# A change to a kernel

A Trainium2 kernel in raw Bass. Each change is traced through the code before it is run; then its result is given, and at the end why.

## The inputs

From the reference program:

~~~python
D_MODEL = 1024
BATCH = 1
SEQ = 512
DEPTH = 2
N_HEADS = 16
N_KV_HEADS = 2
HEAD_DIM = 64
GROUP = N_HEADS // N_KV_HEADS
ROT_DIM = HEAD_DIM // 4
ROPE_THETA = 500000.0
WINDOW = 128
BLOCK = 128
CONV_CH = D_MODEL // 2
CONV_WIDTH = 31
D_FF = -(-(8 * D_MODEL) // (3 * 256)) * 256
EPS = 1e-6
Q_W = N_HEADS * HEAD_DIM
KV_W = N_KV_HEADS * HEAD_DIM
IN_W = Q_W + 2 * KV_W + 2 * CONV_CH + 2 * D_MODEL
SPLITS = tuple(int(s) for s in np.cumsum([Q_W, KV_W, KV_W, CONV_CH, CONV_CH, D_MODEL])[:])
DEPTH_2 = 1
CHUNK = 128
RET_HEADS = 4
RET_DK = 128
RET_DV = 256
RET_QK_W = RET_HEADS * RET_DK
RET_V_W = RET_HEADS * RET_DV
SGU_GROUPS = 4
SGU_W = 1024
SGU_GW = SGU_W // SGU_GROUPS
D_FF_2 = 2816
CONV_W = 3
ROPE_BASE = 10000.0
IN_SPLITS = (RET_QK_W, RET_QK_W, RET_V_W, RET_V_W, SGU_W, SGU_W, D_MODEL, D_MODEL)
IN_W_2 = sum(IN_SPLITS)
_drawn_inputs = setup_inputs
def setup_inputs(seed=0):
    out = dict(first_inputs(seed))
    for name, value in second_inputs(seed + 1).items():
        if name != "x":
            out[name + "_2"] = value
    return out
def setup_inputs(seed=0):
    import zlib
    import numpy as np
    out = dict(_drawn_inputs(seed))
    spreads = {}
    factors = {'norm_mix': 3.009,
     'q_norm': 8.0,
     'k_norm': 8.0,
     'sinks': 18.089,
     'conv_ln_g': 3.41,
     'conv_ln_b': 3.681,
     'sgu_ln_b_2': 20.338,
     'b_spatial_2': 19.359,
     'conv_b_2': 4.06,
     'sgu_ln_g_2': 5.611,
     'g_post_mix_2': 3.79,
     'g_pre_ffn_2': 3.029,
     'g_post_ffn_2': 4.334}
    for name, (base, spread) in spreads.items():
        noise = np.random.default_rng([zlib.crc32(name.encode()), seed]).standard_normal(out[name].shape)
        drawn = base * np.exp(spread * noise) if base else spread * noise
        out[name] = __import__('jax').numpy.asarray(drawn.astype(out[name].dtype))
    for name, factor in factors.items():
        out[name] = (out[name] * factor).astype(out[name].dtype)
    return out
~~~

## The kernel

This version passes the check below. Parts that the changes do not touch are left out, as marked.

~~~python
from contextlib import ExitStack, contextmanager
import itertools
import concourse.bass as bass
from concourse import mybir
import numpy as np
ALU = mybir.AluOpType
ACT = mybir.ActivationFunctionType
F32 = mybir.dt.float32
F32R = mybir.dt.float32r
P = 128
D = 1024
T = 512
KT = D // P
TB = T // P
# ... lines 15 to 18 left out
CT = CONV_CH // P
PADW = T + 32
FF = 2816
FT = FF // P
EPS = 1e-6
# ... lines 24 to 27 left out
CH = 2048
# ... lines 29 to 40 left out
S_SV, S_U, S_SGU, S_RET, S_AR, S_RO, S_OUT, S_UP, S_DOWN = 4, 4, 8, 12, 4, 4, 4, 22, 11
# ... lines 42 to 46 left out
PLAIN = tuple(range(KEPT, FT)) + tuple(range(2 * BLOCK, KEPT))
DOWN_STEPS = ((False, 0), (False, 1), (True, 0), (True, 1), (False, 2), (True, 2), (False, 3), (True, 3))
RING, N_SPOTS = 8, 7
DOWN_CHUNKS = tuple(n for blocks, _ in DOWN_STEPS for n in ((7,) if blocks else (4, 3)))
DOWN_ENDS = tuple(itertools.accumulate(DOWN_CHUNKS))
# ... lines 52 to 57 stand in the diff
C_N = 384
A_QN, A_KN, A_SINK, A_CW, A_CB, A_LG, A_LB, A_GF, A_GN = 0, 1, 2, 18, 142, 146, 150, 154, 162
A_N = 170
B_G0, B_GP, B_GF, B_GO, B_DL, B_CV = 0, 8, 16, 24, 32, 40
B_N = B_CV + 8 * FT
# ... lines 63 to 68 left out
        if sem.name not in self.counts:
# ... lines 70 to 90 left out
        self.eng, self.sem, self.base, self.n = eng, sem, 0, 0
    def up(self, by=1):
        self.n += by
        return by
    def skip(self, by=1):
        self.n += by
    def next(self, by=1):
        self.n += by
        return self.base + self.n
    def now(self, back=0):
        return self.base + (self.n - back)
def program(nc, W, X, CONST, PARL, PARS, ROPE1, ROPE2, SGT, DIST, GOUT, OUT, strides):
    with ExitStack() as ctx:
        def sb(name, shape, dt=F32):
            return ctx.enter_context(nc.sbuf_tensor(name, shape, dt))
        def phase(*tensors):
            made = []
            with ExitStack() as inner:
                for name, shape, dt in tensors:
                    made.append(inner.enter_context(nc.sbuf_tensor(name, shape, dt)))
            return made
# ... lines 112 to 117 stand in the diff
        sumh = sb("sum_hi", [P, T], F32R)
        parl = sb("parl", [P, A_N])
        pars = sb("pars", [P, B_N])
        rstd = sb("rstd", [P, T])
        ssr, sqr = phase(("sum_lo", [P, T], F32R), ("square_lo", [P, 2, T], F32R))
        ssum = sb("ssum", [P, T])
        sq = sb("sq", [P, 2, T])
        tA = sb("tA", [P, T + 2])
        tB = sb("tB", [P, T + 2])
        tC = sb("tC", [P, T])
        tD = sb("tD", [P, T])
        mx = sb("row_max", [P, 8])
# ... lines 130 to 133 left out
        rt = sb("rstd_col", [P, TB])
        mv = sb("mean_var", [P, TB, 2])
        sm = sb("small", [P, 6, 8])
# ... lines 137 to 142 stand in the diff
        xl = sb("in_lo", [P, KT, T], F32R)
        _, _, w3 = phase(("act_hi__", [P, FT, T], F32), ("act__", [P, FT - 2, T], F32), ("w_third_sum", [P, 2, CH // 4], F32))
        acth, actl = phase(("act_hi", [P, FT, T], F32R), ("act_lo", [P, FT, T], F32R))
        _, actf = phase(("act_hi_", [P, FT, T], F32R), ("act", [P, FT, T], F32))
        early = [P, 3, KT // 2, T // 2]
        erh, erl = phase(("early_hi", early, F32R), ("early_lo", early, F32R))
        _, erf = phase(("early_hi_", early, F32R), ("early", early, F32))
        (ga, y, apad, qr, _, kd, _, va, _, pr, pt, _, rope1) = phase(
# ... lines 151 to 167 left out
        _, _, _, yh, yl = phase(
            ("u_gelu_", [P, KT, T], F32), ("sv_hi_", [P, TB, D], F32), ("sv_lo_", [P, TB, D], F32),
            ("y_hi", [P, KT, T], F32R), ("y_lo", [P, KT, T], F32R))
        (msgu, og, dtab, rope2, rqh, rql, rkh, rkl, rvh, rvl, rph, rpl, rqs, rks, rqx) = phase(
# ... lines 172 to 175 left out
            ("q_turned", [P, T], F32), ("k_turned", [P, T], F32), ("q_swapped", [P, T], F32))
        _, _, dist = phase(("msgu_d", [P, KT, T], F32), ("og_d", [P, KT // 2, T], F32), ("dist", [P, 2, DWIN], F32))
# ... lines 178 to 183 stand in the diff
        mm = [psum("mm0", [P, T]), psum("mm1", [P, T])]
        sp = [psum("sp0", [P, 4, 256]), psum("sp1", [P, 4, 256])]
# ... lines 186 to 188 left out
        def sem(name):
            return ctx.enter_context(nc.semaphore(name))
# ... lines 191 to 200 left out
        s_raw = [sem("raw_loaded0"), sem("raw_loaded1")]
        s_front = [sem("front_half_loaded0"), sem("front_half_loaded1")]
        s_whi = sem("w_hi_ready")
        s_w = sem("w_ready")
        s_mm = sem("tile_ready")
        s_half = sem("half_done")
# ... lines 207 to 210 left out
        s_val = sem("vector_value")
# ... lines 212 to 217 left out
        s_sqv = sem("square_for_vector")
# ... lines 219 to 245 left out
        s_do = sem("vector_own")
# ... lines 247 to 254 left out
        s_gout = sem("output_scale_loaded")
        s_xt = sem("x_row_bank_ready")
# ... lines 257 to 266 left out
        s_a3 = [sem("third_sum_by_dma0"), sem("third_sum_by_dma1")]
        s_sm = sem("strassen_product_ready")
# ... lines 269 to 274 stand in the diff
            return og[:, 2 * hd + b // 2, b % 2 * DV:b % 2 * DV + DV]
        kv_rows = [slice(kv * HD, (kv + 1) * HD) for kv in range(2)]
        TH = T // 2
        gout = sq[:, :, :].rearrange("p a t -> p (a t)")
        up_banks = [(mm[0][:], mm[1][:]), (spf[0][:, 0:T], spf[0][:, T:2 * T])]
        four = (*up_banks[0], *up_banks[1])
# ... lines 281 to 286 stand in the diff
        ems, kt, kr, ks = (ga[:, k, :] for k in range(4, KT))
        LEAD = TAPS - 1
        def tile(t, m, lo=0, hi=T):
            if isinstance(m, int):
                return t[:, m, lo:hi]
            return t[:, bass.ds(m, 1), lo:hi].rearrange("p a t -> p (a t)")
        def col(t, c):
            return t[:, c:c + 1] if isinstance(c, int) else t[:, bass.ds(c, 1)]
        def r32(ap):
            return ap.bitcast(F32)
        HK = KT // 2
# ... lines 298 to 343 left out
        def _(e):
            L = Loops(e, "sp", strides)
            w_free, raw_q, k_in, k_turned = (L.count(s) for s in (s_w, s_qr, s_kr, s_kt))
# ... lines 347 to 357 left out
            def load(n, slot, cols=CH):
                e.wait_ge(s_w, w_free.next())
                e.dma_start(raw[:, slot, 0:cols],
                            W[bass.ds(n, 1), :, 0:cols].rearrange("a p c -> (a p) c")).then_inc(s_raw[slot], 16)
            def stage(n0, pairs, cols=(CH, CH)):
                with L.loop(0, pairs) as i:
                    for c in range(2):
                        load(n0 + i * 2 + c, c, cols[c])
# ... lines 366 to 388 left out
            with L.loop(0, DEPTH) as l:
# ... lines 390 to 418 left out
                def pair_weights(n_pair, slot, free, free_third):
                    e.wait_ge(s_so, free)
                    for cs, told in ((slice(2 * OP, CH), s_front[slot]), (slice(0, 2 * OP), s_raw[slot])):
                        e.dma_start(raw[:, slot, cs],
                                    W[bass.ds(n_pair, 1), :, cs].rearrange("a p c -> (a p) c")).then_inc(told, 16)
                    e.wait_ge(s_so, free_third)
                    e.dma_start(w3[:, slot, :], W[bass.ds(n_pair, 1), :, A21].rearrange("a p c -> (a p) c")).then_inc(s_w3[slot], 16)
                for slot in range(2):
                    e.dma_start(w3[:, slot, :],
                                W[bass.ds(n + (gate_up + slot), 1), :, A21].rearrange("a p c -> (a p) c")).then_inc(s_w3[slot], 16)
# ... lines 429 to 459 left out
            load(n + 2, 0)
            load(n + 3, 1)
            for hd in range(RH):
                for i, (to, src, told) in enumerate(((rqx, tA, s_sw), (ssum, tB, s_sk))):
                    e.wait_ge(s_mmf, DEPTH * L_MM + 8 + 8 + 8 + 16 + 2 + 4 * hd + i + 1)
                    swap_halves(to[:], src[:, 0:T], told)
                for c in range(4 + 3 * hd, 7 + 3 * hd):
# ... lines 467 to 480 stand in the diff
        @block.gpsimd
        def _(e):
# ... lines 483 to 485 left out
            guess, scale = L.count(s_qx), L.count(s_qn)
            begun = [L.count(s_w3[0]), L.count(s_w3[1])]
            raws = [L.count(s_raw[0]), L.count(s_raw[1])]
# ... lines 489 to 491 left out
            def sums_by_dma(l, p):
                a, n = p % 2, l * L_CHUNKS + GATE_UP + p
                raws[a].skip(16)
                if p < 2:
                    e.wait_ge(s_raw[a], raws[a].now())
                else:
                    e.wait_ge(s_front[a], fronts[a].next(16))
                e.dma_start(raw[:, a, A21], W[n:n + 1, :, A22].rearrange("a p c -> (a p) c"),
                            accum_op=ALU.add).then_inc(s_a1[a], 16)
                e.wait_ge(s_w3[a], begun[a].next(16))
                e.dma_start(w3[:, a, :], W[n:n + 1, :, A11].rearrange("a p c -> (a p) c"),
                            accum_op=ALU.add).then_inc(s_a3[a], 16)
            def add_squares():
                e.wait_ge(s_zs, zeroed.next())
                for k in range(KT - 1):
# ... lines 507 to 509 left out
                    e.tensor_tensor(ssum[:], ssum[:], sq[:, k % 2, :], ALU.add).then_inc(s_sum, added.up())
                sq_in.skip(1)
                added.skip(1)
            def q_scale():
# ... lines 514 to 522 left out
                e.tensor_tensor(r, r, t, ALU.mult).then_inc(s_qn, scale.up())
# ... lines 524 to 532 left out
            for l in range(0, DEPTH):
# ... lines 534 to 538 left out
                for r in raws:
# ... lines 540 to 542 left out
                for p in range(FT):
                    sums_by_dma(l, p)
# ... lines 545 to 550 stand in the diff
            whi_out, tiles, half, taken = L.count(s_whi), L.count(s_mm), L.count(s_half), L.count(s_mmf)
            raws = [L.count(s_raw[0]), L.count(s_raw[1])]
# ... lines 553 to 557 left out
            high, sums = L.count(s_sh), L.count(s_ds)
# ... lines 559 to 563 left out
            probs, sqv = L.count(s_p), L.count(s_sqv)
# ... lines 565 to 567 left out
            def prep(slot, cols=CH, after_half=False):
                e.wait_ge(s_raw[slot], raws[slot].next(16))
                if after_half:
                    e.wait_ge(s_half, half.next())
                else:
                    e.wait_ge(s_mm, tiles.now())
                e.activation(whi[:, slot, 0:cols], raw[:, slot, 0:cols], ACT.Copy).then_inc(s_whi, whi_out.up())
            def prep_out(c):
                e.wait_ge(s_raw[c % 2], raws[c % 2].next(16))
                e.wait_ge(s_mm, tiles.now())
                e.activation(wo[:, c, 0, :], raw[:, c % 2, :], ACT.Copy).then_inc(s_whi, whi_out.up())
            def prep_part(slot, cs):
                e.activation(whi[:, slot, cs], raw[:, slot, cs], ACT.Copy).then_inc(s_whi, whi_out.up())
            def inverse_root(src, dst, signal=None):
                e.activation(src, src, ACT.Ln).then_inc(s_ao, own.up())
                e.wait_ge(s_ao, own.now())
                told = signal or fn
                e.activation(dst, src, ACT.Exp, scale=-0.5).then_inc(told.sem, told.up())
            def hi(dst, src, scale=1.0):
                e.activation(dst, src, ACT.Copy, scale=scale).then_inc(s_fn, fn.up())
            def square(src, k):
                e.activation(tile(sq, k), src, ACT.Square).then_inc(s_sq, sq_out.up())
# ... lines 590 to 592 left out
            def head_root():
                e.wait_ge(s_msf, misc_taken.next())
                e.activation(ks, kt, ACT.Ln).then_inc(s_ao, own.up())
# ... lines 596 to 604 left out
            def exps(s, h):
# ... lines 606 to 609 left out
                for n in range(TB):
# ... lines 611 to 613 left out
                    last = e.activation(p, p, ACT.Exp, bias=ng[:, j:j + 1], accum_out=ls[:, j:j + 1])
                last.then_inc(s_e, ex.up())
            def normalise(h):
                e.wait_ge(s_rl, dens.next())
                for n in range(TB):
                    p = pr[:, h, n, (P if n == 0 else 0):256]
                    last = e.activation(p, p, ACT.Copy, scale=rl[:, 4 * h + n:4 * h + n + 1])
# ... lines 621 to 1064 left out
            def v_take(hd, b):
                e.wait_ge(s_mm, tiles.next())
                e.activation(values(hd, b), mm[b % 2][:, 0:DV], ACT.Copy, scale=rt[:, b:b + 1],
                             accum_out=mv[:, b, 0:1]).then_inc(s_vt, v_out.up())
# ... lines 1069 to 1149 left out
            def square_half(src, m, hs):
                e.activation(sq[:, m % 2, hs], src[:, m, hs], ACT.Square).then_inc(s_sqv, sqv.up())
# ... lines 1152 to 1154 left out
            def new_x(m, hs, dst):
                e.wait_ge(s_val, val.next())
                hi(xh[:, m, hs], x[:, m, hs], pars[:, B_GF + m:B_GF + m + 1])
                e.activation(dst, x[:, m, hs], ACT.Square).then_inc(s_sqv, sqv.up())
# ... lines 1159 to 1182 left out
            hi(sumh[:], ssum[:])
# ... lines 1184 to 1186 left out
            inverse_root(tD[:], rstd[:])
# ... lines 1188 to 1190 left out
            def gelu():
                taken.skip(2)
# ... lines 1193 to 1204 stand in the diff
                    e.activation(xr[:, b, d * T:d * T + T], bank, ACT.Copy).then_inc(s_xe, 1)
            for i in range(0, S_UP // 2 - 1):
# ... lines 1207 to 1211 left out
            act_high(FT - 2)
            for b in range(1, TB):
                x_rows(b)
# ... lines 1215 to 1233 stand in the diff
            whi_in, w_out, tiles, taken = L.count(s_whi), L.count(s_w), L.count(s_mm), L.count(s_mmf)
            misc, misc_taken, fn, val = L.count(s_ms), L.count(s_msf), L.count(s_fn), L.count(s_val)
# ... lines 1236 to 1239 left out
            raw_q, sums, means, scale, dens = (L.count(s) for s in (s_qr, s_hs, s_hm, s_qn, s_rl))
            o_in, o_taken, gate, gel, par = (L.count(s) for s in (s_o, s_of, s_ga, s_gel, s_par))
            fin, sqv, swaps, k_swaps, k_out = (L.count(s) for s in (s_fin, s_sqv, s_sw, s_sk, s_kr))
# ... lines 1243 to 1260 left out
            TT, TS, STT = e.tensor_tensor, e.tensor_scalar, e.scalar_tensor_tensor
# ... lines 1262 to 1264 left out
            def prep(slot, cols=CH, first=0):
                e.wait_ge(s_whi, whi_in.next())
                TT(wlo[:, slot, first:cols], raw[:, slot, first:cols], r32(whi[:, slot, first:cols]),
                   ALU.subtract).then_inc(s_w, w_out.up())
            def prep_out(c):
                e.wait_ge(s_whi, whi_in.next())
                TT(wo[:, c, 1, :], raw[:, c % 2, :], r32(wo[:, c, 0, :]), ALU.subtract).then_inc(s_w, w_out.up())
            def take(dst, bank, op_in=None):
                e.wait_ge(s_mm, tiles.next())
                TT(dst, four[bank], rstd[:] if op_in is None else op_in, ALU.mult).then_inc(s_mmf, taken.up())
            def mean_square(n, dst):
                e.wait_ge(s_ms, misc.next())
                TS(dst, mi[:], 1.0 / n, EPS, ALU.mult, ALU.add).then_inc(s_msf, misc_taken.up())
# ... lines 1278 to 1282 left out
            def lo(dst, src, hi_, out=None):
                e.wait_ge(s_fn, fn.next())
                told = out or sub
                TT(dst, src, r32(hi_), ALU.subtract).then_inc(told.sem, told.up())
# ... lines 1287 to 1357 left out
            for l in range(0, DEPTH):
                input_norm(ems, zero=False)
                at, tapped = [0], [0] * CT
# ... lines 1361 to 2064 left out
            TT(ssr[:, first], ssum[:, first], r32(sumh[:, first]), ALU.subtract).then_inc(s_rot, rot.up())
# ... lines 2066 to 2085 left out
            e.wait_ge(s_sqv, sqv.next(KT))
            for n in (KT // 2, KT // 4):
                step(TT(z[:, 0:n, second], z[:, 0:n, second], z[:, n:2 * n, second], ALU.add))
            TT(ssum[:, second], z[:, 0, second], z[:, 1, second], ALU.add).then_inc(s_val, val.up())
# ... lines 2090 to 2093 left out
            lo(ssr[:], ssum[:], sumh[:], rot)
            mean_square(D, tD[:])
# ... lines 2096 to 2098 left out
            def take_up(src, bank):
                e.wait_ge(s_mm, tiles.next())
                TT(src[:, 1:T + 1], bank, rstd[:], ALU.mult).then_inc(s_mmf, taken.up())
            def three_taps(b, src, dst):
                e.wait_ge(s_mmf, taken.now())
# ... lines 2104 to 2121 stand in the diff
                    gated_conv(i * 2 + c, b0 + (B_CV + 8 * c), c)
            gated_conv(FT - 2, B_CV + 8 * (FT - 2), 0)
            take_up(tA, up_banks[1][0])
# ... lines 2125 to 2148 stand in the diff
            w_in, tiles, half, taken = L.count(s_w), L.count(s_mm), L.count(s_half), L.count(s_mmf)
            misc, misc_taken, inp, sub, rot = (L.count(s) for s in (s_ms, s_msf, s_in, s_sub, s_rot))
# ... lines 2151 to 2161 left out
            def mm3(out, ah, al, bh, bl, first, last, **kw):
                if out.shape[-1] == 256:
                    out, bh, bl = (t[:, ::-1] for t in (out, bh, bl))
                MM(out, ah, bh, start=first, stop=False, **kw)
                MM(out, ah, bl, start=False, stop=False, **kw)
                return MM(out, al, bh, start=False, stop=last, **kw)
            def product(bank, slot, at, hi_, lo_, ks, ready=None, first=True, last=True):
                for j, k in enumerate(ks):
                    if ready is not None:
                        e.wait_ge(ready.sem, ready.next())
# ... lines 2172 to 2175 left out
            def out_tile(bank, slot, at, hi_, lo_, n_k, ready=None):
                e.wait_ge(s_mmf, taken.next())
                product(bank, slot, at, hi_, lo_, range(n_k), ready).then_inc(s_mm, tiles.up())
# ... lines 2179 to 2221 left out
            def pair(hi_, lo_, ready=None, norm=False):
# ... lines 2223 to 2229 left out
            def plain_part(p, n):
                bank = down_bank(p)
# ... lines 2232 to 2344 left out
            def gated_pair(p):
                a = p % 2
                last = p == FT - 1
# ... lines 2348 to 2369 left out
            def attend(s):
# ... lines 2371 to 2377 left out
                for n in range(TB):
                    w0 = P if n == 0 else 0
                    qt = slice(n * P, (n + 1) * P)
                    kb = slice(max(n - 1, 0) * P, (n + 1) * P)
# ... lines 2382 to 2482 left out
            def token_major(slot, bank, b, ready=None, free=taken):
                e.wait_ge(free.sem, free.next())
                ts = slice(b * P, (b + 1) * P)
                for k in range(KT):
                    if ready is not None:
                        e.wait_ge(ready.sem, ready.next())
                    ws = slice(256 * k, 256 * k + 256)
# ... lines 2490 to 2492 left out
            def wide(slot, b, ready=None, parts=False):
                ts = slice(b * P, (b + 1) * P)
                for j in range(KT // 2):
# ... lines 2496 to 2500 left out
                    ws = slice(T * j, T * j + T)
# ... lines 2502 to 2547 left out
            def retain(hd):
# ... lines 2549 to 2561 left out
                for mb in range(TB):
                    cs = slice(mb * P, (mb + 1) * P)
# ... lines 2564 to 2570 left out
                for d, dst in ((0, ob[:]), (1, spf[0][:, 0:T])):
                    for mb in range(TB):
                        cs = slice(d * P, (d + 1) * P)
# ... lines 2574 to 2632 left out
            e.wait_ge(s_w, w_in.next())
# ... lines 2634 to 2643 left out
            e.wait_ge(s_w, w_in.next())
# ... lines 2645 to 2654 left out
            for j, ks in ((2, range(KT - 3, KT)), (3, range(KT))):
                up_half(j, second, ks).then_inc(s_mm, tiles.up())
            with L.loop(1, S_UP // 2):
                for c, pair_of in enumerate(up_banks):
                    e.wait_ge(s_w, w_in.next())
                    for d, bank in enumerate(pair_of):
                        e.wait_ge(s_mmf, taken.next())
                        half_product(bank, whi[:, c, :], wlo[:, c, :], CH // 2 * d,
                                     slice(0, T)).then_inc(s_mm, tiles.up())
            def turn_x(b):
                left, right = rows[b]
# ... lines 2666 to 2669 left out
                for m in range(KT):
                    bank = (left, right)[m // TB]
# ... lines 2672 to 2712 stand in the diff
    i = np.arange(P)
    j = np.arange(256)
# ... lines 2715 to 2717 left out
def rope_tables(theta, rot, width):
    half = rot // 2
# ... lines 2720 to 2738 left out
def kernel(**inputs):
# ... lines 2740 to 2742 left out
    W = np.zeros((N_CHUNKS, P, CH), np.float32)
    at = [0]
# ... lines 2745 to 2752 left out
        W[at[0]] = m[:, c0:c0 + 256].reshape(KT, P, 256).transpose(1, 0, 2).reshape(P, CH)
# ... lines 2754 to 2800 left out
        all_tiles(a["w_out"][l], OUT_ORDER)
# ... lines 2802 to 2815 left out
    q0, k0, v0, g0, us0, sv0, ar0, as0 = (int(o) for o in offs)
# ... lines 2817 to 2820 left out
    all_tiles(w[:, as0:as0 + D])
    all_tiles(a["w_sgu_o_2"])
    for h in range(RH):
        tiles_chunk((w, q0 + h * DK), (w, k0 + h * DK))
        columns_chunk(w, v0 + h * DV)
        tiles_chunk((w, g0 + h * DV), (w, g0 + h * DV + P))
    all_tiles(w[:, ar0:ar0 + D])
# ... lines 2828 to 2836 stand in the diff
    pars[:, B_GO:B_GO + KT] = by_tile(a["g_post_ffn_2"])
    pars[:, B_G0:B_G0 + KT] = by_tile(a["norm_mix"][0])
    pars[:, B_DL:B_DL + 2 * RH] = np.broadcast_to(a["ret_decay_logit_2"].reshape(-1), (P, 2 * RH))
    cv = np.concatenate([a["conv_w_2"], a["conv_b_2"][None]], 0)
    pars[:, B_CV:] = cv.reshape(4, 2, FT, P).transpose(3, 2, 1, 0).reshape(P, 8 * FT)
    sgt = np.zeros((P, 2 * D + 2 * SGU_G * P), np.float32)
    sgt[:, 0:D] = np.broadcast_to(a["sgu_ln_g_2"], (P, D))
    sgt[:, D:2 * D] = np.broadcast_to(a["sgu_ln_b_2"], (P, D))
    sgt[:, 2 * D:2 * D + SGU_G * P] = np.broadcast_to(a["b_spatial_2"].reshape(-1), (P, SGU_G * P))
    sgt[:, 2 * D + SGU_G * P:] = a["w_spatial_2"].transpose(2, 0, 1).reshape(P, SGU_G * P)
# ... lines 2847 to 2852 left out
    for _ in range(2):
        nc = bacc.Bacc("TRN2", target_bir_lowering=False, num_devices=1)
        args = [nc.dram_tensor(f"in_{n}_dram", v.shape, F32, kind="ExternalInput").ap() for n, v in arrays.items()]
        args.append(nc.dram_tensor("out_0_dram", (P, TB, D), F32, kind="ExternalOutput").ap())
# ... lines 2857 to 2860 left out
~~~

## The check

Each version is built for the chip and then run in the instruction-level simulator with its race detector on. The run must end, and the outputs must be finite and agree with the reference within bounds. A version can fail by a data race, a semaphore race, a deadlock, NaN or inf, wrong values, a read of memory that it has not written, or a refusal by the build. The simulator fills memory that was never written with NaN and refuses most reads of bytes that still belong to an earlier tile.

## Change 1, to the kernel above

~~~diff
--- before.py
+++ after.py
@@ -52,6 +52,10 @@
 D_SPOTS = DOWN_ENDS[-1]
 BLOCK_AT = (0, 3, 3, 3, 1, 2, 0)
 UP_FREES = (0, 1, 3, 4, 5, 6, 2, 7)
+ROW_K, ROW_BLOCK = 6, 8
+ROW_USES = 20
+ROW_A11, ROW_S1, ROW_A12, ROW_S2, ROW_S4, ROW_S3, ROW_A22, ROW_AGAIN = 3, 5, 7, 9, 11, 13, 15, 17
+ROW_ORDER = (2, 3, 0, 1)
 S_CHUNKS = S_SV + S_U + S_SGU + S_RET + S_AR + S_RO + S_OUT + S_UP + S_DOWN
 N_CHUNKS = DEPTH * L_CHUNKS + S_CHUNKS
 C_ID, C_MASK = 0, 128
@@ -112,6 +116,8 @@
         raw = sb("w_raw", [P, 2, CH])
         whi = sb("w_hi", [P, 2, CH], F32R)
         wlo = sb("w_lo", [P, 2, CH], F32R)
+        op2h, op2l = phase(("row_operand2_hi", [P, ROW_BLOCK, T // 2], F32R),
+                           ("row_operand2_lo", [P, ROW_BLOCK, T // 2], F32R))
         x = sb("x", [P, KT, T])
         cst = sb("cst", [P, C_N])
         onr = sb("ones", [P, 2, P], F32R)
@@ -137,6 +143,8 @@
         lg = sb("log_gamma", [P, 8])
         qs = sb("q_scale", [P, 3, 8])
         sb("to_512_bytes", [P, 92])
+        op0h, op0l = phase(("row_operand0_hi", [P, ROW_BLOCK, T // 2], F32R),
+                           ("row_operand0_lo", [P, ROW_BLOCK, T // 2], F32R))
         zr, xr = phase(("z_rows", [P, TB, D], F32), ("x_rows", [P, TB, D], F32))
         xh = sb("in_hi", [P, KT, T], F32R)
         (xf,) = phase(("in_sum", [P, KT, T], F32))
@@ -178,6 +186,10 @@
         _, _, ogh, ogl, ar = phase(
             ("msgu_", [P, KT, T], F32), ("og_", [P, KT, T], F32), ("og_hi", [P, KT, T], F32R),
             ("og_lo", [P, KT, T], F32R), ("sig_ar", [P, KT, T], F32))
+        a6h, a6l, af, chain, op1h, op1l = phase(
+            ("act_first_hi", [P, ROW_K, T], F32R), ("act_first_lo", [P, ROW_K, T], F32R),
+            ("act_rest", [P, 2 * ROW_BLOCK, T], F32), ("w_chain", [P, 2, CH], F32),
+            ("row_operand1_hi", [P, ROW_BLOCK, T // 2], F32R), ("row_operand1_lo", [P, ROW_BLOCK, T // 2], F32R))
         z, wo = phase(("z", [P, KT, T], F32), ("w_out", [P, S_OUT, 2, CH], F32R))
         def psum(name, shape):
             return ctx.enter_context(nc.psum_tensor(name, shape, F32))
@@ -269,6 +281,17 @@
         s_sc = sem("product_copied")
         s_sv = sem("product_taken")
         s_cv = sem("kept_act_ready")
+        s_cr = [sem("chain_loaded0"), sem("chain_loaded1")]
+        s_c3 = [sem("third_begun0"), sem("third_begun1")]
+        s_ca = [sem("sum_by_dma0"), sem("sum_by_dma1")]
+        s_ws = sem("chain_sum_ready")
+        s_dm = sem("row_part_done")
+        s_dc = sem("row_product_copied")
+        s_dt = sem("row_product_taken")
+        s_ts = sem("row_token_sum")
+        s_th = sem("row_operand_high")
+        s_tok = sem("row_operand_ready")
+        s_dr = sem("row_half_ready")
         rstd_c = sq[:, 1, :]
         swapped1 = sq[:, 1, :]
         def values(hd, b):
@@ -281,6 +304,15 @@
         wide_banks = (0, 2, 3, 1)
         rows = [(spf[1][:, 0:T], spf[1][:, T:2 * T]), (ob[:], mi[:]), *up_banks]
         halves = (slice(0, TH), slice(TH, T))
+        bank_11, bank_21, bank_12, bank_22 = ([rows[b][d] for b in bs] for bs, d in
+                                              (((0, 1), 0), ((0, 1), 1), ((2, 3), 0), ((2, 3), 1)))
+        q11, q12, q21, q22 = (af[:, k:k + ROW_BLOCK, h] for k in (0, ROW_BLOCK) for h in halves)
+        t1_sum = x[:, KT // 2:, :].rearrange("p a (b c) -> p (a b) c", b=2)
+        row_copy_1, row_copy_2, row_copy_5 = [tA[:, 0:T], tB[:, 0:T]], [tC[:], tD[:]], [ssum[:], rstd[:]]
+        def row_use(u):
+            return 4 * u + 4 if u < ROW_A11 else 12 + 2 * (u - 2) if u < ROW_AGAIN else 44
+        def row_part(u, i):
+            return row_use(u) - 1 + i
         ident = cst[:, C_ID:C_ID + P]
         ones = onr[:, 0, :].bitcast(F32)
         two = onr[:, 1, 0:P:HD].bitcast(F32)
@@ -467,14 +499,37 @@
                     load(n + c, c % 2)
             stage(n + (4 + 3 * RH), (S_RET + S_AR + S_RO + S_OUT + S_UP - 4 - 3 * RH) // 2)
             n += S_RET + S_AR + S_RO + S_OUT + S_UP
+            c11, c21, c22, c12 = (n + ROW_K // 2 + 2 * i for i in range(4))
+            def row_load(dst, c, landed):
+                e.dma_start(dst, W[c:c + 1].rearrange("a p c -> (a p) c")).then_inc(landed, 16)
+            for h in range(2):
+                row_load(chain[:, h, :], c21 + h, s_cr[h])
             load(n, 0)
             e.wait_ge(s_free, 1)
             e.dma_start(gout, GOUT[:]).then_inc(s_gout, 16)
             load(n + 1, 1)
-            stage(n + 2, S_DOWN // 2 - 1)
-            load(n + S_DOWN - 1, 0)
+            made = lambda u: w_free.now() + 1 + u
+            e.wait_ge(s_w, made(0))
+            row_load(raw[:, 0, :], n + 2, s_raw[0])
+            for h in range(2):
+                e.wait_ge(s_w, made(1 + h))
+                row_load(raw[:, 1 - h, :], c11 + h, s_raw[1 - h])
+            for h in range(2):
+                e.wait_ge(s_ws, 1 + h)
+                row_load(raw[:, 1 - h, :], c12 + h, s_raw[1 - h])
+            for h in range(2):
+                e.wait_ge(s_ws, 3 + h)
+                row_load(raw[:, 1 - h, :], c21 + h, s_c3[h])
+            for h in range(2):
+                e.wait_ge(s_w, made(ROW_S4 + h))
+                row_load(chain[:, h, :], c22 + h, s_cr[h])
+            for h in range(2):
+                e.wait_ge(s_w, made(ROW_S3 + h))
+                row_load(raw[:, 1 - h, :], n + h, s_raw[1 - h])
+            e.wait_ge(s_w, made(ROW_A22))
+            row_load(chain[:, 0, :], n + 2, s_cr[0])
             for j in range(2 * TB):
-                b, cs = j // 2, slice(j % 2 * T, j % 2 * T + T)
+                b, cs = ROW_ORDER[j // 2], slice(j % 2 * T, j % 2 * T + T)
                 e.wait_ge(s_fin, j + 1)
                 e.dma_start(OUT[:, b, cs], zr[:, b, cs]).then_inc(s_out, 16)
             e.wait_ge(s_out, 16 * 2 * TB)
@@ -545,6 +600,14 @@
                 for r in raws:
                     r.skip(16 * (L_DOWN // 2))
                 add_squares()
+            c11 = N_CHUNKS - S_DOWN + ROW_K // 2
+            c22 = c11 + 4
+            for dst, c, begun in (([chain[:, h, :] for h in range(2)], c22, s_cr),
+                                  ([raw[:, 1 - h, :] for h in range(2)], c11, s_c3)):
+                for h in range(2):
+                    e.wait_ge(begun[h], 16)
+                    e.dma_start(dst[h], W[c + h:c + h + 1].rearrange("a p c -> (a p) c"),
+                                accum_op=ALU.add).then_inc(s_ca[h], 16)
         @block.scalar
         def _(e):
             L = Loops(e, "act", strides)
@@ -1193,12 +1256,20 @@
                 e.wait_ge(s_val, val.next())
                 e.activation(tC[:], tC[:], ACT.Gelu_apprx_tanh).then_inc(s_fn, fn.up())
             def act_high(m):
-                e.wait_ge(s_val, val.next())
-                hi(tile(acth, m), tD[:])
+                if m < ROW_K:
+                    e.wait_ge(s_val, val.next())
+                    hi(a6h[:, m, :], tD[:])
+                else:
+                    val.skip(1)
+            def operand_high(dst, src, scale=1.0):
+                e.activation(dst, src, ACT.Copy, scale=scale).then_inc(s_th, 1)
             def gated_conv(m, c):
                 gelu()
                 next_weights(c)
                 act_high(m)
+                if m in (16, 17):
+                    ks = slice((m - 16) * HK, (m - 16) * HK + HK)
+                    operand_high(op1h[:, ks, :], q11[:, ks, :], -1.0)
             def x_rows(b):
                 for d, bank in enumerate(rows[b]):
                     e.wait_ge(s_xt, 2 * b + d + 1)
@@ -1215,19 +1286,78 @@
             gelu()
             act_high(FT - 1)
             e.preload_act_table_set(LN_EXP)
-            for c in range(2, S_DOWN):
-                prep(c % 2, after_half=True)
-            for b, pair in enumerate(rows):
-                for d, bank in enumerate(pair):
-                    e.wait_ge(s_mm, tiles.next())
-                    e.activation((tC, tD)[d][:], bank, ACT.Square, scale=float(D) ** -0.5,
-                                 accum_out=mx[:, 2 * b + d:2 * b + d + 1]).then_inc(s_sqv, sqv.up())
+            def row_high(u, src):
+                e.wait_ge(s_dm, row_use(u - 2))
+                e.activation(whi[:, u % 2, :], src, ACT.Copy).then_inc(s_whi, whi_out.up())
+            def row_high_loaded(u):
+                e.wait_ge(s_raw[u % 2], raws[u % 2].next(16))
+                row_high(u, raw[:, u % 2, :])
+            def row_copies(u, src, dst):
+                for i in range(2):
+                    e.wait_ge(s_dm, row_part(u + 1, i))
+                    e.activation(dst[i], src[i], ACT.Copy).then_inc(s_dc, 1)
+            def row_square(src, b, d, junk):
+                e.wait_ge(s_sqv, sqv.now(1))
+                e.activation(row_copy_1[junk], src, ACT.Square, scale=float(D) ** -0.5,
+                             accum_out=mx[:, 2 * b + d:2 * b + d + 1]).then_inc(s_sqv, sqv.up())
+            def row_root(b, d):
                 e.wait_ge(s_val, val.next())
                 e.wait_ge(s_sqv, sqv.now())
-                e.activation(sm[:, b, 0:1], mx[:, 2 * b + 1:2 * b + 2], ACT.Ln,
+                e.activation(sm[:, b, 0:1], mx[:, 2 * b + d:2 * b + d + 1], ACT.Ln,
                              bias=rt[:, b:b + 1]).then_inc(s_ao, own.up())
                 e.wait_ge(s_ao, own.now())
                 e.activation(rt[:, b:b + 1], sm[:, b, 0:1], ACT.Exp, scale=-0.5).then_inc(s_fn, fn.up())
+            row_high_loaded(2)
+            e.wait_ge(s_ts, 1)
+            operand_high(op2h[:], t1_sum)
+            operand_high(op0h[:], q21)
+            row_high_loaded(ROW_A11)
+            row_high_loaded(ROW_A11 + 1)
+            e.wait_ge(s_ca[0], 16)
+            row_high(ROW_S1, chain[:, 0, :])
+            row_copies(ROW_A11, bank_21, row_copy_1)
+            e.wait_ge(s_ca[1], 16)
+            row_high(ROW_S1 + 1, chain[:, 1, :])
+            e.wait_ge(s_ts, 2)
+            operand_high(op1h[:], q11)
+            row_high_loaded(ROW_A12)
+            row_copies(ROW_S1, bank_12, row_copy_5)
+            row_high_loaded(ROW_A12 + 1)
+            operand_high(op2h[:], q22)
+            for u, n in ((ROW_S2, 1), (ROW_S4, 3)):
+                for h in range(2):
+                    e.wait_ge(s_ws, n + h)
+                    row_high(u + h, chain[:, h, :])
+                    if u == ROW_S4 and h == 0:
+                        row_copies(ROW_S2, bank_21, row_copy_2)
+                        e.wait_ge(s_ts, 3)
+                        operand_high(op1h[:], q12)
+            for b in range(2):
+                e.wait_ge(s_dr, 1 + b)
+                row_square(zr[:, b, 0:T], b, 0, b)
+            for h in range(2):
+                e.wait_ge(s_ca[h], 32)
+                row_high(ROW_S3 + h, raw[:, 1 - h, :])
+            e.wait_ge(s_ts, 4)
+            operand_high(op2h[:], q21)
+            for h in range(2):
+                e.wait_ge(s_cr[h], 32)
+                row_high(ROW_A22 + h, chain[:, h, :])
+            row_high_loaded(ROW_AGAIN)
+            for i in range(2):
+                e.wait_ge(s_dr, 3 + i)
+                row_square(zr[:, 2 + i, T:], 2 + i, 1, i)
+            row_high_loaded(ROW_AGAIN + 1)
+            e.wait_ge(s_cr[0], 48)
+            row_high(ROW_AGAIN + 2, chain[:, 0, :])
+            for i in range(2):
+                e.wait_ge(s_dr, 5 + i)
+                row_square(zr[:, 2 + i, 0:T], 2 + i, 0, i)
+                row_root(2 + i, 0)
+            for i in range(2):
+                e.wait_ge(s_dm, 47 + i)
+                row_square(bank_21[i], i, 1, i)
+                row_root(i, 1)
         @block.vector
         def _(e):
             L = Loops(e, "dve", strides)
@@ -2104,18 +2234,24 @@
                 step(TS(dst[:], src[:, 0:T], col(pars, b), col(pars, b + 3), ALU.mult, ALU.add))
                 step(STT(dst[:], src[:, 1:T + 1], col(pars, b + 1), dst[:], ALU.mult, ALU.add))
                 return STT(dst[:], src[:, 2:T + 2], col(pars, b + 2), dst[:], ALU.mult, ALU.add)
-            def gated_product():
+            def gated_product(m):
                 e.wait_ge(s_do, own.now())
                 e.wait_ge(s_fn, fn.next())
-                TT(tD[:], tC[:], tD[:], ALU.mult).then_inc(s_val, val.up())
+                TT(tD[:] if m < ROW_K else af[:, m - ROW_K, :], tC[:], tD[:], ALU.mult).then_inc(s_val, val.up())
             def gated_conv(m, b0, c):
                 take_up(tA, up_banks[c][0])
                 three_taps(b0, tA, tC).then_inc(s_val, val.up())
                 take_up(tB, up_banks[c][1])
                 three_taps(b0 + 4, tB, tD).then_inc(s_do, own.up())
-                gated_product()
+                gated_product(m)
                 prep(1 - c)
-                lo(tile(actl, m), tD[:], tile(acth, m))
+                if m < ROW_K:
+                    lo(a6l[:, m, :], tD[:], a6h[:, m, :])
+                if m in (17, 18):
+                    ks = slice((m - 17) * HK, (m - 17) * HK + HK)
+                    e.wait_ge(s_th, m - 16)
+                    STT(op1l[:, ks, :], q11[:, ks, :], -1.0, r32(op1h[:, ks, :]), ALU.mult,
+                        ALU.subtract).then_inc(s_tok, 1)
             for i in range(0, S_UP // 2 - 1):
                 b0 = e.snap(i * 16)
                 for c in range(2):
@@ -2125,24 +2261,90 @@
             take_up(tB, up_banks[1][1])
             three_taps(B_CV + 8 * (FT - 1), tA, tC).then_inc(s_val, val.up())
             three_taps(B_CV + 8 * (FT - 1) + 4, tB, tD).then_inc(s_do, own.up())
-            gated_product()
-            lo(tile(actl, FT - 1), tD[:], tile(acth, FT - 1))
-            for c in range(2, S_DOWN):
-                prep(c % 2)
-            e.wait_ge(s_gout, 16)
-            for b, pair in enumerate(rows):
-                for d, bank in enumerate(pair):
-                    cs = slice(d * T, d * T + T)
-                    e.wait_ge(s_sqv, sqv.next())
-                    if d == 0:
-                        TS(rt[:, b:b + 1], mx[:, 2 * b:2 * b + 1], EPS, None, ALU.add).then_inc(s_val, val.up())
-                    TT(zr[:, b, cs], bank, gout[:, cs], ALU.mult).then_inc(s_do, own.up())
+            gated_product(FT - 1)
+            def row_low(u, src):
+                e.wait_ge(s_whi, whi_in.next())
+                TT(wlo[:, u % 2, :], src, r32(whi[:, u % 2, :]), ALU.subtract).then_inc(s_w, w_out.up())
+            def row_low_raw(u):
+                row_low(u, raw[:, u % 2, :])
+            def operand_low(n, dst, src, high):
+                e.wait_ge(s_th, n)
+                TT(dst[:], src, r32(high[:]), ALU.subtract).then_inc(s_tok, 1)
+            def token_sum(dst, a, b, op):
+                TT(dst, a, b, op).then_inc(s_ts, 1)
+            def chain_sum(h):
+                TT(chain[:, h, :], chain[:, h, :], raw[:, 1 - h, :], ALU.add).then_inc(s_ws, 1)
+            def early_half(b, d):
+                TS(rt[:, b:b + 1], mx[:, 2 * b + d:2 * b + d + 1], EPS, None, ALU.add).then_inc(s_val, val.up())
+                cs = slice(d * T, d * T + T)
+                TT(zr[:, b, cs], zr[:, b, cs], gout[:, cs], ALU.mult).then_inc(s_do, own.up())
+            def output_row(b):
                 e.wait_ge(s_fn, fn.next())
                 e.wait_ge(s_do, own.now())
                 for d in range(2):
                     cs = slice(d * T, d * T + T)
                     STT(zr[:, b, cs], zr[:, b, cs], rt[:, b:b + 1], xr[:, b, cs],
                         ALU.mult, ALU.add).then_inc(s_fin, fin.up())
+            row_low_raw(2)
+            e.wait_ge(s_xt, 2 * TB)
+            e.wait_ge(s_val, val.now())
+            token_sum(t1_sum, q11, q12, ALU.subtract)
+            e.wait_ge(s_ts, 1)
+            token_sum(q11, t1_sum, q22, ALU.add)
+            token_sum(q12, q12, q22, ALU.subtract)
+            row_low_raw(ROW_A11)
+            operand_low(3, op2l, t1_sum, op2h)
+            operand_low(4, op0l, q21, op0h)
+            row_low_raw(ROW_A11 + 1)
+            e.wait_ge(s_ts, 2)
+            token_sum(q21, q21, q11, ALU.subtract)
+            for h in range(2):
+                row_low(ROW_S1 + h, chain[:, h, :])
+                chain_sum(h)
+            operand_low(5, op1l, q11, op1h)
+            row_low_raw(ROW_A12)
+            row_low_raw(ROW_A12 + 1)
+            operand_low(6, op2l, q22, op2h)
+            for h in range(2):
+                row_low(ROW_S2 + h, chain[:, h, :])
+                chain_sum(h)
+            for b in range(2):
+                e.wait_ge(s_dm, row_use(ROW_A12 + 1))
+                e.wait_ge(s_dc, 1 + b)
+                TT(zr[:, b, 0:T], bank_11[b], row_copy_1[b], ALU.subtract).then_inc(s_dr, 1)
+            row_low(ROW_S4, chain[:, 0, :])
+            row_low(ROW_S4 + 1, chain[:, 1, :])
+            operand_low(7, op1l, q12, op1h)
+            for h in range(2):
+                row_low(ROW_S3 + h, raw[:, 1 - h, :])
+            operand_low(8, op2l, q21, op2h)
+            row_low(ROW_A22, chain[:, 0, :])
+            for i in range(2):
+                e.wait_ge(s_dm, row_part(ROW_S3 + 1, i))
+                TT(zr[:, 2 + i, T:], bank_21[i], row_copy_5[i], ALU.subtract).then_inc(s_dt, 1)
+            row_low(ROW_A22 + 1, chain[:, 1, :])
+            for i in range(2):
+                e.wait_ge(s_dt, 1 + i)
+                TT(zr[:, 2 + i, T:], zr[:, 2 + i, T:], bank_22[i], ALU.add).then_inc(s_dr, 1)
+            row_low_raw(ROW_AGAIN)
+            row_low_raw(ROW_AGAIN + 1)
+            row_low(ROW_AGAIN + 2, chain[:, 0, :])
+            e.wait_ge(s_gout, 16)
+            e.wait_ge(s_sqv, sqv.next(4))
+            for b, d in ((2, 1), (3, 1), (0, 0), (1, 0)):
+                early_half(b, d)
+            for i in range(2):
+                e.wait_ge(s_dm, 45 + i)
+                z0 = zr[:, 2 + i, 0:T]
+                TT(z0, bank_12[i], row_copy_2[i], ALU.subtract).then_inc(s_dr, 1)
+                e.wait_ge(s_sqv, sqv.next())
+                TT(z0, z0, gout[:, 0:T], ALU.mult).then_inc(s_do, own.up())
+                output_row(2 + i)
+            for i in range(2):
+                e.wait_ge(s_dm, 47 + i)
+                sqv.skip(1)
+                TT(zr[:, i, T:], bank_21[i], gout[:, T:], ALU.mult).then_inc(s_do, own.up())
+                output_row(i)
         @block.tensor
         def _(e):
             L = Loops(e, "pe", strides)
@@ -2672,41 +2874,66 @@
                     ins = e.transpose(bank[:, m % TB * P:m % TB * P + P], x[:, m, b * P:(b + 1) * P], ident)
                     if m % TB == TB - 1:
                         ins.then_inc(s_xt, 1)
-            def rows_product(c, b, d):
+            def part_done(ins):
+                ins.then_inc(s_dm, 1)
+            def plain_rows(u, b, d, first=False, last=False):
+                p = u % ROW_AGAIN
                 for j in range(2):
-                    k = 2 * c + j
+                    k = 2 * p + j
                     ws = slice(j * D + d * T, j * D + d * T + T)
                     ts = slice(b * P, (b + 1) * P)
-                    if b == d == 0:
+                    if u < ROW_A11 and b == d == 0:
                         e.wait_ge(s_sub, sub.next())
-                    if k == 0:
+                    if first and j == 0:
                         e.wait_ge(s_xe, 2 * b + d + 1)
-                    ins = mm3(rows[b][d], acth[:, k, ts], actl[:, k, ts], whi[:, c % 2, ws], wlo[:, c % 2, ws],
-                              k == 0, k == FT - 1)
+                    ins = mm3(rows[b][d], a6h[:, k, ts], a6l[:, k, ts], whi[:, u % 2, ws], wlo[:, u % 2, ws],
+                              first and j == 0, last and j == 1, skip_group_check=True)
                 return ins
+            def block_rows(u, banks, hi_, lo_, first, ready=None):
+                for h in range(2):
+                    e.wait_ge(s_w, w_in.next())
+                    for i in range(2):
+                        if ready is not None and h == 0:
+                            e.wait_ge(ready[0], ready[1] + i)
+                        for j in range(HK):
+                            k, ts = h * HK + j, slice(i * P, i * P + P)
+                            ws = slice(j * T, j * T + T)
+                            ins = mm3(banks[i], hi_[:, k, ts], lo_[:, k, ts], whi[:, (u + h) % 2, ws],
+                                      wlo[:, (u + h) % 2, ws], first and h == j == 0, h == 1 and j == HK - 1,
+                                      skip_group_check=True)
+                        part_done(ins)
             for b in range(TB - 1):
                 turn_x(b)
-            last = S_DOWN - 1
-            for c in range(last - 1):
+            for u in range(ROW_A11):
                 e.wait_ge(s_w, w_in.next())
-                for b in range(TB):
-                    if c == 0 and b == TB - 2:
+                for b, d in ((0, 0), (1, 0), (2, 1), (3, 1)):
+                    if u == 0 and b == 2:
                         turn_x(TB - 1)
-                    for d in range(2):
-                        ins = rows_product(c, b, d)
-                ins.then_inc(s_half, half.up())
+                    part_done(plain_rows(u, b, d, u == 0, u == ROW_A11 - 1))
+            e.wait_ge(s_tok, 2)
+            block_rows(ROW_A11, bank_21, op1h, op1l, True)
+            e.wait_ge(s_tok, 3)
+            block_rows(ROW_S1, bank_12, op2h, op2l, True)
+            e.wait_ge(s_tok, 4)
+            block_rows(ROW_A12, bank_11, op0h, op0l, False)
+            e.wait_ge(s_tok, 5)
+            block_rows(ROW_S2, bank_21, op1h, op1l, False, (s_dc, 1))
+            e.wait_ge(s_tok, 6)
+            block_rows(ROW_S4, bank_12, op2h, op2l, False, (s_dc, 3))
+            e.wait_ge(s_tok, 7)
+            block_rows(ROW_S3, bank_21, op1h, op1l, False, (s_dc, 5))
+            e.wait_ge(s_tok, 8)
+            block_rows(ROW_A22, bank_21, op2h, op2l, False, (s_dt, 1))
+            late = ((2, 0), (3, 0), (0, 1), (1, 1))
             e.wait_ge(s_w, w_in.next())
-            for b in range(2):
-                for d in range(2):
-                    rows_product(last - 1, b, d)
+            for b, d in late:
+                part_done(plain_rows(ROW_AGAIN, b, d))
             e.wait_ge(s_w, w_in.next())
-            for b in range(2):
-                for d in range(2):
-                    rows_product(last, b, d).then_inc(s_mm, tiles.up())
-            for b in range(2, TB):
-                for d in range(2):
-                    rows_product(last - 1, b, d)
-                    rows_product(last, b, d).then_inc(s_mm, tiles.up())
+            for n, (b, d) in enumerate(late):
+                plain_rows(ROW_AGAIN + 1, b, d)
+                if n == 0:
+                    e.wait_ge(s_w, w_in.next())
+                part_done(plain_rows(ROW_AGAIN + 2, b, d, last=True))
 def constants():
     c = np.zeros((P, C_N), np.float32)
     c[:, C_ID:C_ID + P] = np.eye(P)
@@ -2828,9 +3055,16 @@
     all_tiles(a["w_ret_o_2"])
     all_tiles(a["w_out_2"])
     up_chunks(a["w_up_2"])
-    for c in range(S_DOWN):
-        W[at[0]] = a["w_down_2"][2 * c * P:2 * (c + 1) * P].reshape(2, P, D).transpose(1, 0, 2).reshape(P, CH)
+    w = a["w_down_2"]
+    for c in range(ROW_K // 2):
+        W[at[0]] = w[2 * c * P:2 * (c + 1) * P].reshape(2, P, D).transpose(1, 0, 2).reshape(P, CH)
         at[0] += 1
+    for i, kb in ((0, 0), (1, 0), (1, 1), (0, 1)):
+        k0 = (ROW_K + ROW_BLOCK * kb) * P
+        for r0 in (k0, k0 + ROW_BLOCK // 2 * P):
+            r = w[r0:r0 + ROW_BLOCK // 2 * P, i * T:i * T + T]
+            W[at[0]] = r.reshape(ROW_BLOCK // 2, P, T).transpose(1, 0, 2).reshape(P, CH)
+            at[0] += 1
     assert at[0] == N_CHUNKS
     pars[:, B_GP:B_GP + KT] = by_tile(a["g_post_mix_2"])
     pars[:, B_GF:B_GF + KT] = by_tile(a["g_pre_ffn_2"])
~~~

### Trace

1. Hunks in diff order.
- ROW constants. ROW_USES is not used in printed lines.
- Phase op2h/op2l (8+8 KiB) at the base of `x`. Phase op0h/op0l (16 KiB) at the base of `zr`/`xh`.
- Phase a6h, a6l, af, chain, op1h, op1l: 12+12+32+16+8+8 = 88 KiB, the size of acth+actl.
- Fourteen semaphores: s_cr, s_c3, s_ca (two each), s_ws, s_dm, s_dc, s_dt, s_ts, s_th, s_tok, s_dr.
- Bank groups, q slices, row copies, row_use and row_part.
- SP: chain and raw loads, output order 2,3,0,1. GpSimd: four accumulating DMAs.
- Scalar: act_high, operand_high, row_* functions. Vector: af, token sums, chain sums, row lows, outputs. PE: plain and block products.
- Host: three plain chunks, then eight block chunks.

2. Is the algebra right? Chunks give c11=n+3, c21=n+5, c22=n+7, c12=n+9, and GpSimd's `c22 = c11 + 4` agrees; 3+8 = 11 = S_DOWN. Let P1 = -A11·q11. The chain runs S1=A21+A22, S2=S1+A11, S4=S2+A12; S3=A21+A11. t1=q11-q12, T2=t1+q22. bank_21 is P1, then +S2·T2, +S3·(q12-q22), +A22·(q21-T2). bank_12 is S1·t1+S4·q22. Outputs: bank_11 with A12·q21 minus copy 1 gives A11q11+A12q21; bank_12 minus copy 2 gives A11q12+A12q22 on expansion; bank_21 before A22, minus copy 5, gives A21q12+A22q22. The last bank_21 gives A21q11+A22q21. Plain K rows reach bank_11 and bank_22 early, bank_12 and bank_21 late. The values are right.

3. Do weight slots and counts match? s_dm: plain 4, 8, 12; block uses 3 to 16 give 14 to 40; late 44, then 45 to 48. `row_use(3)`=14, `row_use(16)`=40, `row_use(17)`=44. `row_high(u)` waits for use u-2, the last reader of slot u%2: u=2 waits 4, u=9 waits 22, u=19 waits 44. Vector writes wlo only after s_whi, so it inherits that wait. Both engines go through u=2..19 in order. Raw loads on slots 0,1,0,1,0,1,0,1,0 match row_high_loaded at 2,3,4,7,8,17,18 after the first two.

4. Is a raw or chain slot reloaded too early? c11 waits `made(1+h)`. c12 waits s_ws 1+h, after the chain sum that reads c11. c21 waits s_ws 3+h. Then s_c3 lets GpSimd add c11, and scalar waits s_ca 32. c22 waits made(11+h); the repeats wait made(13+h) and made(15). The second s_ca increment needs s_ws 3+h, so it cannot meet the first wait for 16. Each reader is covered, and accumulation starts only at the full 16.

5. Can chain land on live w_out? Chain is at 56 to 72 KiB, inside wo (16 to 80). SP gets there after issuing the last up load, which waits on s_w for a late up chunk; that preparation follows finished up products, hence the output projection in PE order. Covered.

6. Aliases. t1_sum is op2l itself. Scalar reads it into op2h at s_th 3, vector makes T2 from it before that, then `operand_low(3, ...)` rewrites it elementwise in place. `wait_ge(s_xt, 2 * TB)` protects x from the transposes. op0h/op0l cover zr's 16 KiB; the first zr write waits `row_use(ROW_A12 + 1)`=24, when op0 has no reader left. tA/tB, tC/tD, ssum and rstd are free after s_ts 1.

7. Operand reuse. op1 becomes T2 after row_copies waits 15, 16, the end of A11; it becomes q12 after 27, 28, the end of S2. op2 becomes q22 after row_high(8) waits 20, and q21 after row_high(14) waits 32. q21 is overwritten only after operand_low(4). At m=16 gelu's s_val wait covers products to m=15, so q11 (m 6 to 13) exists; s_th 1, 2 are waited at m=17, 18. Act counts: six s_sub increments for six PE waits; skipped s_val counts match vector's products.

8. PSUM starts and rewrites. PE waits s_xe 1,3,6,8 before A11 starts bank_21, so all row copies are out. S2 waits s_dc 1,2, S4 waits 3,4, S3 waits 5,6, A22 waits s_dt 1,2. `start` is set once per group and bits survive reads. The copies and vector reads before the tail touch distinct banks or are ordered through s_dc and s_dm.

9. Is there a cycle? At the tightest place, scalar row_high(12) waits ws 4 and dm 28; vector has issued chain_sum(1) before its dm 24 wait; PE reaches 28 with low10 and tok5. Later row_high(17) waits dm 38, needing s_dt, which vector gives after low15 and dm 35, 36. No cycle found.

10. Tail on rows 2, 3: vector writes z0, scalar squares z0 on s_dr 5+i, vector waits `sqv.next()` before scaling. Roots 2,3,0,1 match early_half and output_row. The alternating junk destinations wait s_sqv.

11. Tail on rows 0, 1. Scalar: `e.wait_ge(s_dm, 47 + i)`, then `row_square(bank_21[i], i, 1, i)`. Vector: `e.wait_ge(s_dm, 47 + i)`, `sqv.skip(1)`, `TT(zr[:, i, T:], bank_21[i], gout[:, T:], ALU.mult)`. Does anything order the two reads? skip emits no wait. The scalar's s_val wait comes in row_root, after the square, and was met by early_half. Vector's s_fn wait is in output_row, after the TT. The removed loop had `e.wait_ge(s_sqv, sqv.next())` ahead of every bank read. For i=0 both engines may start on s_dm 47 over all partitions of `spf[1][:, T:2 * T]`; for i=1 over `mi`. The Trainium skill's PSUM page counts ScalarE read against VectorE read on one bank and quadrant as a collision with an error and wrong data. The pair stays open.

12. Weighing. Algebra, slots, aliases and waits up to s_dm 46 hold. The single fault is step 11: two engines on one PSUM bank released by the same value, with the separating wait removed. Its data are only read, so a detector blind to read pairs would pass it; the chip's rule includes reads. The forecast is an unordered PSUM bank conflict at the last two row tiles.

Verdict before the run: it fails with a data race (chance of passing: 30 in 100).

### Result

The version failed with a data race.

~~~text
PsumBankConflict: PSUM bank conflict (core 0): DVE READ(sp1) and the earlier Activation READ(sp1) both use PSUM bank 5, partitions 0-31, and nothing orders them: the earlier instruction is Activation instruction #1610 and engine DVE is only synchronized with Activation instructions through #1609.
Prior Instruction I-4474 : ACT Activation wait:S[square_for_vector]>=37 out=[dt.float32@tA_set:[[514, 128], [1, 512]], dt.float32@row_max_set+1:[[8, 128], [1, 1]]] in=[dt.float32@sp1_set+512:[[1024, 128], [1, 512]], 0, 0.03125, 0] func=ActivationFunctionType.Square  update:S[square_for_vector]++1
Current Instruction I-9680 : DVE TensorTensor wait:S[row_part_done]>=47 out=[dt.float32@z_rows_set+512:[[4096, 128], [1, 512]]] in=[dt.float32@sp1_set+512:[[1024, 128], [1, 512]], dt.float32@sq_set+512:[[1024, 128], [1, 512]]] op=AluOpType.mult  update:S[vector_own]++1
~~~

## Trying a fix

Step 11 names this fault: Activation #1610, the square of `bank_21[0]`, and I-9680 on DVE both read sp1's bank 5 after `row_part_done` 47. `sqv.skip(1)` counts the square without waiting. A real wait there must order both tail reads, for i = 0 and 1.

~~~diff
--- before.py
+++ after.py
@@ -2343,5 +2343,5 @@
             for i in range(2):
                 e.wait_ge(s_dm, 47 + i)
-                sqv.skip(1)
+                e.wait_ge(s_sqv, sqv.next())
                 TT(zr[:, i, T:], bank_21[i], gout[:, T:], ALU.mult).then_inc(s_do, own.up())
                 output_row(i)
~~~

The square's own wait for 37 puts its increment at 39, and the vector count after 4 + 1 + 1 squares asks for exactly that next value. The scalar squares need only s_dm and earlier s_sqv values, and row_root's s_val was given by early_half, so no cycle appears. What remains is a fault later in the tail or in the values; rows, roots and output order match. Chance of passing: 88 in 100.

The patched version passed the check.

The run confirms the repair: the check, race detector included, passes with both tail reads ordered, though the patched version was not run on a chip. It cures the fault at i = 0 and i = 1, which share the mended loop line. What it gives up is the overlap of the vector multiply with the scalar square on one bank, which the rule forbids.

## Why change 1 failed

The deciding rule is the Trainium skill's page on PSUM: two engines must not access one bank and quadrant together, reads against reads included. Before the change, `e.wait_ge(s_sqv, sqv.next())` stood ahead of each of vector's bank reads in the output tail. By that page a chip could raise `PSUM_COLLISION` and return wrong data; not run there.

The trace in hindsight. The forecast of a failure was right, and by the true cause. Step 11 decided it with "skip emits no wait". The failing run stopped at i=0, so it did not show the same gap at i=1, on `mi`; the patched version closes both.

Step 6 is loose where it says "vector makes T2 from it before that". The scalar copy and the T2 sum are both released by `s_ts` 1, and no printed line orders one before the other. Both only read `t1_sum`, so nothing breaks.

Step 5 rests partly on left-out preparation and PE lines. The doubt in step 12 about a detector "blind to read pairs" is settled: it reports them. The pass of the patched version supports the conclusions of steps 2 to 10 in the simulator.

To carry over. When a restructured tail turns a semaphore wait into a count skip, check whether that wait was the only thing keeping two engines' accesses to one PSUM bank and quadrant apart, two reads included; a shared "product done" wait releases both at once.
